# A change to a kernel

A Trainium2 kernel in raw Bass. Each change is traced through the code before it is run; then its result is given, and at the end why.

## The inputs

From the reference program:

~~~python
D_MODEL = 1024
BATCH = 1
SEQ = 1024
DEPTH = 2
DEC_BATCH = 8
DEC_SEQ = 8
PAST_LEN = 8192
PAGE_SIZE = 128
N_AB_LAYERS = (DEPTH + 1) // 2
N_CD_LAYERS = DEPTH // 2
D_A = D_MODEL // 2
CONV_A = 3
N_HEADS_B = 8
NOPE_DIM = 64
ROPE_DIM = 32
V_DIM = 64
Q_RANK = 384
KV_RANK = 256
ROPE_THETA = 10000.0
Q_BLOCK = 128
D_C = D_MODEL // 2
CONV_C = 31
D_D = D_MODEL // 2
G_D = 8
CHUNK = 128
D_FF = ((8 * D_MODEL // 3 + 255) // 256) * 256
D_IN_AB = 3 * D_A + Q_RANK + KV_RANK + ROPE_DIM
D_MIX_AB = D_A + N_HEADS_B * V_DIM
D_IN_CD = 2 * D_C + 2 * D_D
D_MIX_CD = D_C + D_D
EPS = 1e-6
NEG_INF = -1e30
SCALE_B = (NOPE_DIM + ROPE_DIM) ** -0.5
kernel_name = 'hybrid_shortconv_mla_conformer_gmlp_step'
~~~

The reference program's inputs, by name, type and shape:

~~~text
x_prompt: float32 [1, 1024, 1024]
x_sample: float32 [8, 8, 1024]
cache_ckv: float32 [1, 640, 128, 256]
cache_kpe: float32 [1, 640, 128, 32]
state_conv_a: float32 [1, 8, 2, 512]
state_conv_c: float32 [1, 8, 30, 512]
page_table: int32 [8, 64]
c_prompt: float32 [1, 1024]
c_sample: float32 [8, 1024]
w_mod: float32 [2, 1024, 6144]
b_mod: float32 [2, 6144]
norm_mix_pre: float32 [2, 1024]
norm_mix_post: float32 [2, 1024]
norm_ffn_pre: float32 [2, 1024]
norm_ffn_post: float32 [2, 1024]
w_in_ab: float32 [1, 1024, 2208]
conv_a_w: float32 [1, 3, 512]
q_norm: float32 [1, 384]
w_q_up: float32 [1, 384, 768]
kv_norm: float32 [1, 256]
w_kv_up: float32 [1, 256, 1024]
w_out_ab: float32 [1, 1024, 1024]
w_in_cd: float32 [1, 1024, 2048]
conv_c_w: float32 [1, 31, 512]
conv_c_b: float32 [1, 512]
ln_c_g: float32 [1, 512]
ln_c_b: float32 [1, 512]
ln_v_g: float32 [1, 512]
ln_v_b: float32 [1, 512]
w_spatial: float32 [1, 8, 128, 128]
b_spatial: float32 [1, 8, 128]
w_out_cd: float32 [1, 1024, 1024]
w_ffn_gate: float32 [2, 1024, 2816]
w_ffn_up: float32 [2, 1024, 2816]
w_ffn_down: float32 [2, 2816, 1024]
~~~

## The kernel

This version passes the check below. Parts that the changes do not touch are left out, as marked.

~~~python
from contextlib import ExitStack
from types import SimpleNamespace
import numpy as np
import concourse.bass as bass
from concourse import mybir
ALU = mybir.AluOpType
ACT = mybir.ActivationFunctionType
AX = mybir.AxisListType
F32 = mybir.dt.float32
F32R = mybir.dt.float32r
I32 = mybir.dt.int32
ds = bass.ds
P = 128
D = 1024
KD = D // P
# ... lines 16 to 18 left out
T = NPR + NSA
# ... lines 20 to 29 left out
FF = 2816
FG = 256
NFG = FF // FG
# ... lines 33 to 35 left out
SCALE = float(QH) ** -0.5
# ... lines 37 to 44 left out
M_SHM, M_SCM, M_GM, M_SHF, M_SCF, M_GF = 0, 8, 16, 24, 32, 40
# ... lines 46 to 53 left out
def apart(eng, passed):
    eng.sem_inc(passed, 1)
# ... lines 56 to 63 left out
def sems(nc, cm, *names):
    made = [nc.alloc_semaphore(f"{n}_{nc.next_id()}") for n in names]
    cm.owned += made
    return made
def tile(nc, cm, name, shape, dt=F32):
    return cm.enter_context(nc.sbuf_tensor(f"{name}_{nc.next_id()}", shape, dt))
def samples(ap):
    return ap[:, NPR:T].rearrange("p (b t) -> p b t", b=NB)
def stage_setup(c):
    nc = c.nc
    with Stage(nc) as cm:
# ... lines 75 to 79 left out
        loaded, ones_set, sig, act_in, turned, copied = sems(
            nc, cm, "loaded", "ones_set", "sig", "silu_c", "turned", "copied")
        block = cm.enter_context(nc.Block())
        par = [(0, 0, c.b_mod.rearrange("l (r p) -> (l r) p", p=P))]
        for r0, src in ((R_MIXPRE, c.norm_mix_pre), (R_MIXPOST, c.norm_mix_post),
                        (R_FFNPRE, c.norm_ffn_pre), (R_FFNPOST, c.norm_ffn_post),
                        (R_QN, c.q_norm), (R_KVN, c.kv_norm), (R_CB, c.conv_c_b),
                        (R_LG, c.ln_c_g), (R_LB, c.ln_c_b)):
# ... lines 88 to 92 left out
        def _(sp):
            sp.dma_start(c.cst[:, :], c.consts).then_inc(loaded, 16)
            for t, r0, src in par:
                sp.dma_start(nat[r0:r0 + src.shape[0], t, :], src).then_inc(loaded, 16)
            sp.dma_start(cn[0:1, :], c.c_prompt).then_inc(loaded, 16)
            sp.dma_start(cn[1:9, :], c.c_sample).then_inc(loaded, 16)
            sp.dma_start(san[:, :], c.state_conv_a.rearrange("l b k d -> (l b k) d")).then_inc(loaded, 16)
            sp.dma_start(scn[:, :, :], c.state_conv_c.rearrange("l (h b) k d -> (l b k) h d", h=2)
                         ).then_inc(loaded, 16)
            sp.dma_start(c.pages[:, :], c.page_table.rearrange("(o b) n -> o (b n)", o=1)).then_inc(loaded, 16)
        @block.gpsimd
        def _(pool):
            pool.memset(c.ones[:, :], 1.0).then_inc(ones_set, 1)
        @block.scalar
        def _(act):
            act.wait_ge(loaded, 16 * (n_loads))
            act.activation(csg[:, :], cn[:, :], ACT.Sigmoid).then_inc(sig, 1)
# ... lines 110 to 138 left out
def stage_modulation(c):
    nc = c.nc
    W = 512
    NPAN = 6 * D // W
    B = 3
    NGR = 2 * NPAN // B
    with Stage(nc) as cm:
        raw = [tile(nc, cm, f"w_mod{u}", [P, KD, W]) for u in range(B)]
# ... lines 147 to 150 left out
        c_hi, c_lo, hi_done, lo_done, made, copied, folded, taken, scaled, passed, pe_passed = sems(
            nc, cm, "c_hi", "c_lo", "hi_done", "lo_done", "made", "copied", "folded", "taken", "scaled", "passed",
            "pe_passed")
        block = cm.enter_context(nc.Block())
        @block.sync
        def _(sp):
            for l in range(2):
                with sp.Fori(0, NPAN // B) as i:
                    for u in range(B):
                        sp.wait_ge(lo_done, NPAN * l + B * i + u + 1)
                        apart(sp, passed)
                        sp.dma_start(raw[u][:, :, :], w_cols(c.w_mod[l], i * B * W + u * W, W)).then_inc(mod_in[u], 16)
# ... lines 163 to 174 left out
        def _(act):
            act.activation(c18[:, :, 0:9], c.cT[:, :, :], ACT.Copy).then_inc(c_hi, 1)
            def hi(i, u):
                act.wait_ge(mod_in[u], 16 * i + 16)
                act.wait_ge(made, B * i + u + 1)
                act.activation(wm[u][:, 0, :, :], raw[u][:, :, :], ACT.Copy).then_inc(hi_done, 1)
            def out(i, u):
                act.wait_ge(made, B * i + u + 4)
                act.wait_ge(folded, B * i + u + 1)
                act.activation(mt[u][:, :], c.ps[0:18, u, :], ACT.Copy).then_inc(copied, 1)
            pipeline(act, hi, 2, out)
        @block.tensor
        def _(pe):
            pe.sem_inc(made, 3)
            pe.sem_inc(folded, 3)
            pe.wait_ge(c_lo, 1)
            def products(i, u):
                pe.wait_ge(lo_done, B * i + u + 4)
# ... lines 193 to 198 left out
                ins.then_inc(made, 1)
# ... lines 200 to 209 left out
        def _(dve):
            dve.sem_inc(lo_done, 3)
            dve.sem_inc(taken, 3)
            dve.sem_inc(copied, 3)
            dve.wait_ge(c_hi, 1)
            dve.tensor_tensor(c18[:, :, 9:18], c.cT[:, :, :], c18[:, :, 0:9].bitcast(F32), ALU.subtract).then_inc(c_lo, 1)
            def lo(i, u):
                dve.wait_ge(hi_done, B * i + u + 1)
                dve.tensor_tensor(wm[u][:, 1, :, :], raw[u][:, :, :], wm[u][:, 0, :, :].bitcast(F32),
                                  ALU.subtract).then_inc(lo_done, 1)
            def bias(i, u):
# ... lines 221 to 223 left out
                dve.tensor_tensor(c.mod[:, ds(n0, 4), :], c.ps[:, B + u, 0:36].rearrange("p (n v) -> p n v", v=9),
                                  b, ALU.add).then_inc(taken, 1)
# ... lines 226 to 236 left out
def stage_load_x(c, X):
    nc = c.nc
    with Stage(nc) as cm:
        xin = [tile(nc, cm, f"x_nat{u}", [P, D]) for u in range(2)]
        xin_s = tile(nc, cm, "x_nat_s", [NSA, D])
        x_in = sems(nc, cm, "x_in0", "x_in1")
        xs_in, turned, copied = sems(nc, cm, "xs_in", "turned", "copied")
        ps = [c.ps[:, 2 * u:2 * u + 2, :].rearrange("p a (b n) -> p (a b) n", n=P) for u in range(3)]
        block = cm.enter_context(nc.Block())
        @block.sync
        def _(sp):
            sp.dma_start(xin_s[:, :], c.x_sample.rearrange("b t d -> (b t) d")).then_inc(xs_in, 16)
            with sp.Fori(0, NPR // P // 2) as i:
                for u in range(2):
                    sp.wait_ge(turned, 2 * i + u + 1)
                    sp.dma_start(xin[u][:, :], c.x_prompt[0, ds(i * 2 * P + u * P, P), :]).then_inc(x_in[u], 16)
        @block.tensor
        def _(pe):
            pe.sem_inc(turned, 2)
            with pe.Fori(0, NPR // P // 2) as i:
                for u in range(2):
                    pe.wait_ge(x_in[u], 16 * i + 16)
# ... lines 259 to 267 left out
        def _(dve):
            dve.sem_inc(copied, 2)
            with dve.Fori(0, NPR // P // 2) as i:
                for u in range(2):
                    dve.wait_ge(turned, 2 * i + u + 3)
                    dve.tensor_copy(X[:, :, ds(i * 2 * P + u * P, P)], ps[u]).then_inc(copied, 1)
            dve.wait_ge(turned, 3 + NPR // P)
            dve.tensor_copy(X[:, :, NPR:T], ps[2][:, :, 0:NSA])
def stage_store_x(c, X):
    nc = c.nc
    with Stage(nc) as cm:
        xo = [tile(nc, cm, f"y_nat{u}", [P, D]) for u in range(2)]
        y_out = sems(nc, cm, "y_out0", "y_out1")
        turned, copied = sems(nc, cm, "turned", "copied")
        block = cm.enter_context(nc.Block())
        NTL = NPR // P + 1
        @block.tensor
        def _(pe):
            for t in range(NTL):
                n = P if t < NTL - 1 else NSA
                if t >= 2:
                    pe.wait_ge(copied, t - 1)
                for k in range(KD):
                    ins = pe.transpose(c.ps[0:n, 2 * (t % 2) + k // 4, (k % 4) * P:(k % 4 + 1) * P],
                                       X[:, k, t * P:t * P + n], c.ident)
                ins.then_inc(turned, 1)
        @block.vector
        def _(dve):
            for t in range(NTL):
                n = P if t < NTL - 1 else NSA
                dve.wait_ge(turned, t + 1)
                if t >= 2:
                    dve.wait_ge(y_out[t % 2], 16 * (t // 2))
                dve.tensor_copy(xo[t % 2][0:n, :].rearrange("p (a n) -> p a n", a=2),
                                c.ps[0:n, 2 * (t % 2):2 * (t % 2) + 2, :]).then_inc(copied, 1)
        @block.sync
        def _(sp):
            for t in range(NTL):
                sp.wait_ge(copied, t + 1)
                dst = c.y_prompt[0, t * P:(t + 1) * P, :] if t < NTL - 1 else c.y_sample.rearrange("b t d -> (b t) d")
                n = P if t < NTL - 1 else NSA
                sp.dma_start(dst, xo[t % 2][0:n, :]).then_inc(y_out[t % 2], 16)
            sp.wait_ge(y_out[0], 16 * ((NTL + 1) // 2))
            sp.wait_ge(y_out[1], 16 * (NTL // 2))
def sum_quarters(pe, c, bank, sq, start, stop):
    for q in range(4):
        ins = pe.matmul(c.ps[32 * q:32 * q + 32, bank, 0:Q], c.ones[:, 0:32], sq[:, q * Q:(q + 1) * Q],
                        start=start, stop=stop, skip_group_check=True)
    return ins
def spread_quarters(pe, c, bank, packed):
    for q in range(4):
# ... lines 319 to 328 stand in the diff
        hs = tile(nc, cm, "h_samples", [P, KD, NSA])
        rs = [tile(nc, cm, f"row_scale{j}", [P, T]) for j in range(2)]
        packed = tile(nc, cm, "packed_scale", [P, Q])
        (x_in, x_out, squared, paired, summed, inverse, rooted, spread, scale_set, res_s, gated, added_dve, added_pool, pre_s, scaled,
# ... lines 333 to 345 stand in the diff
            else:
                eng.wait_ge(added_dve, k + 1 - sum(p < k for p in BY_POOL))
        def lo_set(eng, k):
            if k in BY_POOL:
                eng.wait_ge(lo_pool, BY_POOL.index(k) + 1)
            else:
                eng.wait_ge(lo_dve, k + 1 - sum(p < k for p in BY_POOL))
        @block.sync
# ... lines 354 to 359 stand in the diff
                    sp.wait_ge(added_pool, len(BY_POOL))
                sp.dma_start(spill, X[:, :, :]).then_inc(x_out, 16)
                sp.wait_ge(x_out, 16)
# ... lines 363 to 372 stand in the diff
                        added(act, k)
                    act.activation(sq[k % 4][:, :], src(k), ACT.Square, scale=D ** -0.5).then_inc(squared, 1)
                act.wait_ge(inverse, 2 * j + 2)
                act.activation(packed[:, :], packed[:, :], ACT.Sqrt).then_inc(rooted, 1)
                act.wait_ge(spread, j + 1)
                act.activation(quads(rs[j][:, :]), c.ps[:, 4 * j:4 * j + 4, 0:Q], ACT.Copy).then_inc(scale_set, 1)
            if pre:
                mb = NM * pre[0] + pre[2]
                for k in range(KD):
                    act.wait_ge(scaled, k + 1)
                    b = c.mod[:, mb + k, 0:1]
                    if k in BY_POOL:
                        act.activation(h[k % 3][:, :], h[k % 3][:, :], ACT.Identity, bias=b).then_inc(shifted, 1)
                        act.wait_ge(shifted, BY_POOL.index(k) + 1)
                        act.activation(HS[:, 0, k, 0:NPR], h[k % 3][:, :], ACT.Copy).then_inc(hi_done, 1)
                    else:
                        act.activation(HS[:, 0, k, 0:NPR], h[k % 3][:, :], ACT.Identity, bias=b).then_inc(hi_done, 1)
                act.wait_ge(pre_s, 3)
                act.activation(HS[:, 0, :, NPR:T], hs[:, :, :], ACT.Copy).then_inc(hi_done, 1)
        @block.tensor
        def _(pe):
            for j, (src, n) in enumerate(phases):
# ... lines 395 to 403 stand in the diff
        def _(dve):
            def row_scales(j):
# ... lines 406 to 412 stand in the diff
                dve.wait_ge(inverse, 2 * j + 1)
                dve.reciprocal(packed[:, :], packed[:, :]).then_inc(inverse, 1)
                dve.wait_ge(scale_set, j + 1)
            def of_samples(part, l):
                m = NM * l + part
                return c.mod[:, m:m + KD, 1:9].unsqueeze(3).broadcast_to([P, KD, NB, NT])
            def by_seq(ap):
                return ap.rearrange("p k (b t) -> p k b t", b=NB)
            if res:
                l, part = res
                m0 = NM * l + part
                row_scales(0)
# ... lines 425 to 430 stand in the diff
                    if k == 0:
# ... lines 432 to 440 stand in the diff
                j = len(phases) - 1
                row_scales(j)
                r = rs[j]
                step = Link(dve, pre_s)
                def low(k):
                    if k not in BY_POOL:
                        dve.wait_ge(hi_done, k + 1)
                        dve.scalar_tensor_tensor(out=HS[:, 1, k, 0:NPR], in0=h[k % 3][:, :], scalar=c.mod[:, mb + k, 0:1],
                                                 in1=HS[:, 0, k, 0:NPR].bitcast(F32), op0=ALU.add, op1=ALU.subtract
                                                 ).then_inc(lo_dve, 1)
                for k in range(KD):
                    if k >= 3:
                        lo_set(dve, k - 3)
                    dve.scalar_tensor_tensor(out=h[k % 3][:, :], in0=X[:, k, 0:NPR], scalar=c.mod[:, ma + k, 0:1],
# ... lines 455 to 457 left out
                    if k == 0:
                        step(dve.tensor_tensor(hs[:, :, :], X[:, :, NPR:T],
                                               r[:, NPR:T].unsqueeze(1).broadcast_to([P, KD, NSA]), ALU.mult))
                    elif k == 1:
                        step(dve.tensor_tensor(by_seq(hs[:, :, :]), by_seq(hs[:, :, :]), of_samples(p_scale, l), ALU.mult))
                    elif k == 2:
                        step(dve.tensor_tensor(by_seq(hs[:, :, :]), by_seq(hs[:, :, :]), of_samples(p_shift, l), ALU.add))
                low(KD - 1)
                dve.wait_ge(hi_done, KD + 1)
                dve.tensor_tensor(HS[:, 1, :, NPR:T], hs[:, :, :], HS[:, 0, :, NPR:T].bitcast(F32), ALU.subtract
                                  ).then_inc(lo_dve, 1)
        @block.gpsimd
        def _(pool):
            if res:
                if load is not None:
                    pool.wait_ge(x_in, 16)
                pool.wait_ge(res_s, 2)
                for k in BY_POOL:
                    pool.wait_ge(gated, k + 1)
                    pool.tensor_tensor(X[:, k, :], X[:, k, :], Y[:, k, :], ALU.add).then_inc(added_pool, 1)
            if pre:
                for k in BY_POOL:
                    pool.wait_ge(hi_done, k + 1)
                    pool.tensor_tensor(HS[:, 1, k, 0:NPR], h[k % 3][:, :], HS[:, 0, k, 0:NPR].bitcast(F32),
                                       ALU.subtract).then_inc(lo_pool, 1)
class Stream:
    def __init__(self, c, cm, K, KM=P):
        nc = c.nc
        self.c, self.K = c, K
        self.raw = [tile(nc, cm, f"w_raw{u}", [P, K, KM]) for u in range(2)]
        self.w = [tile(nc, cm, f"w_split{u}", [P, 2, K, KM], F32R) for u in range(2)]
        self.loaded = sems(nc, cm, "w_loaded0", "w_loaded1")
        self.hi_done = sems(nc, cm, "w_hi0", "w_hi1")
        self.lo_done = sems(nc, cm, "w_lo0", "w_lo1")
        self.computed, self.emptied, self.passed = sems(nc, cm, "computed", "emptied", "passed")
    def set(self, u):
        return self.c.ps[:, 4 * u:4 * u + 4, 0:Q]
    def load(self, sp, u, turn, src, m=P):
        sp.wait_ge(self.lo_done[u], turn + 1)
        apart(sp, self.passed)
        sp.dma_start(self.raw[u][:, :, 0:m], src).then_inc(self.loaded[u], 16)
    def hi(self, act, u, turn, n, m=P):
        act.wait_ge(self.loaded[u], 16 * turn + 16)
        act.wait_ge(self.computed, n + 1)
        act.activation(self.w[u][:, 0, :, 0:m], self.raw[u][:, :, 0:m], ACT.Copy).then_inc(self.hi_done[u], 1)
    def lo(self, pool, u, turn, m=P):
        pool.wait_ge(self.hi_done[u], turn + 1)
        pool.tensor_tensor(self.w[u][:, 1, :, 0:m], self.raw[u][:, :, 0:m], self.w[u][:, 0, :, 0:m].bitcast(F32),
                           ALU.subtract).then_inc(self.lo_done[u], 1)
    def start(self, pe=None, act=None, pool=None):
        if pe is not None:
            pe.sem_inc(self.computed, 2)
        if act is not None:
            act.sem_inc(self.emptied, 2)
        if pool is not None:
            pool.sem_inc(self.lo_done[0], 1)
            pool.sem_inc(self.lo_done[1], 1)
    def products(self, pe, u, turn, n, HS, m=P):
# ... lines 516 to 523 stand in the diff
                                start=(k == 0 and j == 0), stop=(k == K - 1 and j == 2))
    return ins
def w_cols(w, start, m=P):
# ... lines 527 to 537 stand in the diff
        def _(sp):
            with sp.Fori(0, NI) as i:
                for u in range(2):
                    S.load(sp, u, i, w_cols(w, i * 2 * P + u * P))
            sp.dma_start(X[:, :, :], spill).then_inc(x_in, 16)
            sp.wait_ge(x_in, 16)
        @block.gpsimd
        def _(pool):
            S.start(pool=pool)
            with pool.Fori(0, NI) as i:
                for u in range(2):
                    S.lo(pool, u, i)
        @block.tensor
        def _(pe):
            S.start(pe=pe)
            with pe.Fori(0, NI) as i:
                for u in range(2):
                    S.products(pe, u, i, 2 * i + u, HS)
        @block.scalar
        def _(act):
            S.start(act=act)
            S.hi(act, 0, 0, 0)
# ... lines 560 to 580 stand in the diff
        wd = tile(nc, cm, "wd_split", [P, 2, NF, D], F32R)
        split = [wg, wu, wd]
        sg = tile(nc, cm, "sg", [P, T])
        gu = tile(nc, cm, "gu", [P, T])
        hid = tile(nc, cm, "hid", [P, 2, NF, T], F32R)
        loaded = sems(nc, cm, "wg_in", "wu_in", "wd_in")
        hi_done = sems(nc, cm, "wg_hi", "wu_hi", "wd_hi")
# ... lines 588 to 593 stand in the diff
        def fills_before(i):
            return FIRST + PER * (i - 1)
        PLACE0 = {"g0": 0, "u0": 1, "g1": 2, "u1": 3}
        PLACE = {"g0": 0, "d": 1, "u0": 9, "g1": 10, "u1": 11}
        def at(i, what):
            if isinstance(i, int) and i == 0:
                return PLACE0[what]
# ... lines 601 to 618 stand in the diff
            if j == 0:
                eng.wait_ge(computed, at(i - 1, "g1") + 1)
            elif j == 1:
                eng.wait_ge(computed, at(i - 1, "u1") + 1)
            else:
                eng.wait_ge(computed, at(i, "d") + 8)
        def to_hi(act, j, i):
            act.wait_ge(loaded[j], 16 * i + 16)
            w_free(act, j, i)
            act.activation(split[j][:, 0, :, :], raw[j][:, :, :], ACT.Copy).then_inc(hi_done[j], 1)
        def to_lo(pool, j, i):
            pool.wait_ge(hi_done[j], i + 1)
            pool.tensor_tensor(split[j][:, 1, :, :], raw[j][:, :, :], split[j][:, 0, :, :].bitcast(F32),
                               ALU.subtract).then_inc(lo_done[j], 1)
        @block.gpsimd
# ... lines 634 to 640 stand in the diff
                to_lo(pool, 0, i)
                to_lo(pool, 1, i)
                to_lo(pool, 2, i)
        @block.scalar
        def _(act):
            def sigmoid(i, f):
                n = at(i, f"g{f}")
                act.wait_ge(computed, n + 1)
                act.wait_ge(gated, 2 * i + f + 1)
                act.activation(quads(sg[:, :]), sets[0], ACT.Sigmoid).then_inc(sig_done, 1)
# ... lines 651 to 658 stand in the diff
            to_hi(act, 0, 1)
            hidden_hi(0, 1)
            to_hi(act, 1, 1)
            def step(i, last):
                sigmoid(i, 0)
                to_hi(act, 2, i)
                hidden_hi(i, 0)
                sigmoid(i, 1)
                if not last:
                    to_hi(act, 0, i + 1)
                hidden_hi(i, 1)
                if not last:
                    to_hi(act, 1, i + 1)
            with act.Fori(1, NFG - 1) as i:
                step(i, False)
            step(NFG - 1, True)
        @block.tensor
        def _(pe):
            def free_set(n):
                if isinstance(n, int) and n < 2:
                    return
                pe.wait_ge(emptied, n - 1)
            def gate(i, f):
                n = at(i, f"g{f}")
                free_set(n)
                pe.wait_ge(lo_done[0], i + 2)
                three_pass(pe, c.ps, 0, wg, HS, KD, f * P, P).then_inc(computed, 1)
            def up(i, f):
                n = at(i, f"u{f}")
                free_set(n)
                pe.wait_ge(lo_done[1], i + 2)
                three_pass(pe, c.ps, 4, wu, HS, KD, f * P, P).then_inc(computed, 1)
            def down(i, n0, b0):
                pe.wait_ge(hid_lo, 2 * i + 2)
                pe.wait_ge(lo_done[2], i + 2)
# ... lines 694 to 700 stand in the diff
            with pe.Fori(1, NFG) as i:
                gate(i, 0)
                down(i - 1, at(i, "d"), 1)
                up(i, 0)
                gate(i, 1)
                up(i, 1)
# ... lines 707 to 712 stand in the diff
            def gate(i, f):
                dve.wait_ge(sig_done, 2 * i + f + 1)
                dve.tensor_tensor(quads(sg[:, :]), quads(sg[:, :]), sets[0], ALU.mult).then_inc(emptied, 1)
            def up(i, f):
                n = at(i, f"u{f}")
                dve.wait_ge(computed, n + 1)
                dve.wait_ge(emptied, at(i, f"g{f}") + 1)
                dve.tensor_tensor(quads(gu[:, :]), quads(sg[:, :]), sets[1], ALU.mult).then_inc(gated, 1)
            def lower(i, f):
                dve.wait_ge(hid_hi, 2 * i + f + 1)
                dve.sem_inc(emptied, 1)
                dve.tensor_tensor(hid[:, 1, f, :], gu[:, :], hid[:, 0, f, :].bitcast(F32), ALU.subtract).then_inc(hid_lo, 1)
            def down(n0, b0):
                for d in range(KD):
                    dve.wait_ge(computed, n0 + d + 1)
                    dve.tensor_tensor(quads(Y[:, d, :]), quads(Y[:, d, :]), sets[(b0 + d) % 2], ALU.add).then_inc(emptied, 1)
# ... lines 729 to 731 left out
            gate(0, 0)
            up_and_lower(0, 0)
            gate(0, 1)
            up_and_lower(0, 1)
            with dve.Fori(1, NFG) as i:
                gate(i, 0)
# ... lines 738 to 742 left out
def stage_ab_in(c, HS, ya, cq, ckv, kq):
    nc = c.nc
    w = c.w_in_ab[0]
    with Stage(nc) as cm:
        S = Stream(c, cm, KD)
# ... lines 748 to 751 left out
        conv_step, got_z, made_ya, last_set, last_turned, last_out, stored = sems(
            nc, cm, "conv_step", "got_z", "made_ya", "last_set", "last_turned", "last_out", "stored")
        block = cm.enter_context(nc.Block())
# ... lines 755 to 757 left out
        def _(sp):
            with sp.Fori(0, 2) as i:
                for s in range(6):
                    S.load(sp, s % 2, 3 * i + s // 2, w_cols(w, i * 2 * P + (order[s % 3] * DA + (s // 3) * P)))
            for s, col in enumerate(tail):
                S.load(sp, s % 2, 6 + s // 2, w_cols(w, col))
            sp.wait_ge(last_out, 1)
            sp.dma_start(c.new_a_p[0, 0], last_t[0:2, :]).then_inc(stored, 16)
            sp.dma_start(c.new_a_s[0].rearrange("b k d -> (b k) d"), last_t[2:18, :]).then_inc(stored, 16)
            sp.wait_ge(stored, 32)
        @block.gpsimd
        def _(pool):
            S.start(pool=pool)
            with pool.Fori(0, 2) as i:
                for s in range(6):
                    S.lo(pool, s % 2, 3 * i + s // 2)
            for s in range(len(tail)):
                S.lo(pool, s % 2, 6 + s // 2)
        @block.tensor
        def _(pe):
# ... lines 778 to 784 left out
            pe.wait_ge(S.emptied, 20)
# ... lines 786 to 789 left out
        def _(act):
# ... lines 791 to 793 left out
            def empty(n, u, dst, lo=0, hi=P):
                act.wait_ge(S.computed, n + 3)
                act.activation(quads(dst), S.set(u)[lo:hi], ACT.Copy).then_inc(S.emptied, 1)
# ... lines 797 to 812 left out
        def _(dve):
            dve.sem_inc(got_z, 1)
            dve.sem_inc(made_ya, 1)
            STEPS = 5
            def conv(i, e):
# ... lines 818 to 821 left out
                dve.wait_ge(S.emptied, 6 * i + 3 * e + 4)
# ... lines 823 to 835 left out
                dve.wait_ge(S.emptied, 6 * i + 3 * e + 5)
                dve.tensor_tensor(ya[:, ds(j, 1), :], to[:, None, :], y[:, None, :], ALU.mult).then_inc(made_ya, 1)
                dve.wait_ge(made_ya, j + 2)
                dve.sem_inc(conv_step, 1)
# ... lines 840 to 842 left out
            dve.sem_inc(last_set, 2)
            dve.wait_ge(last_turned, 1)
            dve.tensor_copy(last_t[:, :], c.ps[0:18, 0, 0:DA]).then_inc(last_out, 1)
def stage_ab_norms(c, ya, cq, ckv, kq, cos, sin, ctok):
    nc = c.nc
    with Stage(nc) as cm:
        sq = [tile(nc, cm, f"squares{u}", [P, T]) for u in range(3)]
# ... lines 850 to 854 left out
        tables, swapped, rope_step, turned, copied, stored, squared, summed, inverse, rooted, spread, scale_set, normed = sems(
            nc, cm, "tables", "swapped", "rope_step", "turned", "copied", "stored", "squared", "summed", "inverse",
            "rooted", "spread", "scale_set", "normed")
        block = cm.enter_context(nc.Block())
# ... lines 859 to 862 left out
        def _(sp):
            sp.dma_start(cos[64:96, :], c.rope[0]).then_inc(tables, 16)
            sp.dma_start(sin[64:96, :], c.rope[1]).then_inc(tables, 16)
            sp.wait_ge(copied, NTL)
            sp.dma_start(c.new_ckv_p[0, 0].rearrange("(t p) r -> p t r", p=P), ct[:, :, :]).then_inc(stored, 16)
            sp.dma_start(c.new_kpe_p[0, 0].rearrange("(t p) r -> p t r", p=P), kt[:, 0:NTL - 1, :]).then_inc(stored, 16)
            sp.dma_start(c.new_ckv_s[0].rearrange("b t r -> (b t) r"), ctok[:, :]).then_inc(stored, 16)
            sp.dma_start(c.new_kpe_s[0].rearrange("b t r -> (b t) r"), kt[0:NSA, NTL - 1, :]).then_inc(stored, 16)
            sp.wait_ge(stored, 64)
        @block.scalar
        def _(act):
            for n, (src, k, width, _r, _j) in enumerate(parts):
                if n >= 3:
                    act.wait_ge(summed, n - 2)
                act.activation(sq[n % 3][:, :], src[:, k, :], ACT.Square, scale=width ** -0.5).then_inc(squared, 1)
            act.wait_ge(inverse, 2)
            act.activation(packed[:, :, :], packed[:, :, :], ACT.Sqrt).then_inc(rooted, 1)
            for j in range(2):
                act.wait_ge(spread, j + 1)
                act.activation(quads(rs[j][:, :]), c.ps[:, 4 - 4 * j:8 - 4 * j, 0:Q], ACT.Copy).then_inc(scale_set, 1)
# ... lines 883 to 907 left out
        def _(dve):
# ... lines 909 to 918 left out
            def norm(n):
                src, k, _w, row, j = parts[n]
# ... lines 921 to 934 left out
def stage_attention(c, cq, ckv, kq, cos, sin, yb, qlat, qpe):
    nc = c.nc
    NQ = NPR // P
    with Stage(nc) as cm:
# ... lines 939 to 956 left out
        block = cm.enter_context(nc.Block())
        sc = [c.ps[:, 2 * u:2 * u + 2, :].rearrange("p a n -> p (a n)") for u in range(2)]
# ... lines 959 to 1045 left out
        def _(act):
            def exp(i, e, b):
# ... lines 1048 to 1052 left out
                act.activation(pr[b % 2][:, 0:n], sc[b % 2][:, 0:n], ACT.Exp, bias=st[b % 2][:, 1:2],
                               scale=SCALE, accum_out=st[b % 2][:, 2:3]).then_inc(exped, 1)
# ... lines 1055 to 1131 left out
    R = NH * NT
# ... lines 1133 to 1162 left out
        block = cm.enter_context(nc.Block())
# ... lines 1164 to 1421 left out
        (hi_done, lo_done) = sems(nc, cm, "hi_done", "lo_done")
        block = cm.enter_context(nc.Block())
        @block.scalar
        def _(act):
            for k in range(KD):
                act.activation(HS[:, 0, k, :], parts[k // KA][:, k % KA, :], ACT.Copy).then_inc(hi_done, 1)
        @block.vector
        def _(dve):
            for k in range(KD):
                dve.wait_ge(hi_done, k + 1)
                dve.tensor_tensor(HS[:, 1, k, :], parts[k // KA][:, k % KA, :], HS[:, 0, k, :].bitcast(F32),
                                  ALU.subtract).then_inc(lo_done, 1)
# ... lines 1434 to 1437 left out
        S = Stream(c, cm, KD)
# ... lines 1439 to 1445 left out
        block = cm.enter_context(nc.Block())
# ... lines 1447 to 1463 left out
        def _(pool):
            S.start(pool=pool)
            with pool.Fori(0, 2 * KA) as i:
                for u in range(2):
                    S.lo(pool, u, i)
        @block.tensor
        def _(pe):
            S.start(pe=pe)
            with pe.Fori(0, 2 * KA) as i:
                for u in range(2):
                    S.products(pe, u, i, 2 * i + u, HS)
            pe.wait_ge(S.emptied, 4 * KA + 2)
            pe.wait_ge(got_z, 2 * KA + 4)
            for k in range(KA):
                ins = pe.transpose(c.ps[0:H0 + NSA, 0, k * P:(k + 1) * P], last[:, k, :], c.ident)
            ins.then_inc(turned, 1)
# ... lines 1480 to 1545 left out
def stage_cd_norms(c, yc, U, V, HS):
# ... lines 1547 to 1549 left out
    with ExitStack() as sc:
# ... lines 1551 to 1553 left out
        with Stage(nc) as cm:
# ... lines 1555 to 1560 left out
            sq = [tile(nc, cm, f"squares{u}", [P, T]) for u in range(2)]
# ... lines 1562 to 1573 left out
            def _(sp):
                sp.dma_start(wn[:, :, :], c.w_spatial[0].rearrange("g t s -> t g s")).then_inc(w_in, 16)
                sp.dma_start(gb[:, 0, :], c.ln_v_g.partition_broadcast(P).rearrange("q l d -> q (l d)")).then_inc(w_in, 16)
                sp.dma_start(gb[:, 1, :], c.ln_v_b.partition_broadcast(P).rearrange("q l d -> q (l d)")).then_inc(w_in, 16)
                sp.wait_ge(v_set, NTL)
                sp.dma_start(c.new_v_s[0].rearrange("b t d -> (b t) d"), vn[0:NSA, NTL - 1, :]).then_inc(stored, 16)
                sp.wait_ge(stored, 16)
# ... lines 1581 to 1612 left out
            def _(act):
# ... lines 1614 to 1628 left out
                for t, n in enumerate(rows):
                    act.activation(vn[0:n, t, :], vn[0:n, t, :], ACT.Identity, bias=nmr[0:n, t:t + 1],
                                   scale=rstd[0:n, t:t + 1]).then_inc(v_normed, 1)
# ... lines 1632 to 1638 left out
            def _(dve):
# ... lines 1640 to 1652 left out
                dve.tensor_scalar(packed[:, :], c.ps[:, 7, 0:Q], EPS, None, ALU.add).then_inc(inverse, 1)
# ... lines 1654 to 1680 left out
                for k in range(KA):
                    dve.wait_ge(sig_done, k + 1)
                    dve.scalar_tensor_tensor(out=yc[:, k, :], in0=yc[:, k, :], scalar=c.par[:, 1, R_LB + k:R_LB + k + 1],
                                             in1=sq[k % 2][:, :], op0=ALU.add, op1=ALU.mult).then_inc(gated, 1)
            @block.gpsimd
            def _(pool):
                for t, n in enumerate(rows):
                    pool.wait_ge(v_scaled, t + 1)
                    pool.tensor_tensor(vn[0:n, t, :], vn[0:n, t, :], gb[0:n, 1, :], ALU.add).then_inc(v_set, 1)
        with Stage(nc) as cm:
            bias = tile(nc, cm, "b_sp", [P, KA, P])
            b_in, made, biased, gated, y_hi, y_lo, u_hi, u_lo = sems(
# ... lines 1693 to 1696 left out
            def _(sp):
                for g in range(GD):
                    e = VD * (g % 2)
                    sp.dma_start(bias[e:e + VD, g // 2, :], c.b_spatial[0, g:g + 1, :].partition_broadcast(VD)
                                 .rearrange("q a t -> q (a t)")).then_inc(b_in, 16)
            @block.tensor
            def _(pe):
                for t, n in enumerate(rows):
                    if t == NTL - 1:
                        pe.wait_ge(gated, 1)
# ... lines 1707 to 1711 left out
                    ins.then_inc(made, 1)
            @block.scalar
            def _(act):
                for k in range(KA):
                    act.activation(HS[:, 0, k, :], yc[:, k, :], ACT.Copy).then_inc(y_hi, 1)
                act.wait_ge(gated, ALL)
                for k in range(KA):
                    act.activation(HS[:, 0, KA + k, :], U[:, k, :], ACT.Copy).then_inc(u_hi, 1)
            @block.gpsimd
            def _(pool):
                for k in range(KA):
                    pool.wait_ge(y_hi, k + 1)
                    pool.tensor_tensor(HS[:, 1, k, :], yc[:, k, :], HS[:, 0, k, :].bitcast(F32), ALU.subtract
                                       ).then_inc(y_lo, 1)
                pool.wait_ge(u_hi, 1)
                pool.tensor_tensor(HS[:, 1, KA, :], U[:, 0, :], HS[:, 0, KA, :].bitcast(F32), ALU.subtract
                                   ).then_inc(u_lo, 1)
            @block.vector
            def _(dve):
                dve.wait_ge(b_in, 16 * GD)
                for t in range(NTL):
                    dve.wait_ge(made, t + 1)
                    if t < NTL - 1:
                        sv = c.ps[:, t, :].rearrange("p (k t) -> p k t", k=KA)
                        dve.tensor_tensor(sv, sv, bias[:, :, :], ALU.add).then_inc(biased, 1)
                        dve.wait_ge(biased, t + 1)
                        u = U[:, :, t * P:(t + 1) * P]
                        dve.tensor_tensor(u, u, sv, ALU.mult).then_inc(gated, 1)
                    else:
                        for k in range(KA):
                            sv = c.ps[:, 0, k * NSA:(k + 1) * NSA].rearrange("p (b t) -> p b t", b=NB)
                            bb = bias[:, k, 0:NT].unsqueeze(1).broadcast_to([P, NB, NT])
                            dve.tensor_tensor(sv, sv, bb, ALU.add).then_inc(biased, 1)
                            dve.wait_ge(biased, t + k + 1)
                            u = samples(U[:, k, :])
                            dve.tensor_tensor(u, u, sv, ALU.mult).then_inc(gated, 1)
# ... lines 1748 to 1751 left out
def build(nc, a, o):
# ... lines 1753 to 1755 left out
    spill = nc.dram_tensor("x_spill", (P, KD, T), F32).ap()
    with ExitStack() as cm:
        c.ps = cm.enter_context(nc.psum_tensor("ps", [P, 8, 512], F32))
# ... lines 1759 to 1766 left out
        c.Y = tile(nc, cm, "Y", [P, KD, T])
# ... lines 1768 to 1778 left out
        HS = tile(nc, cm, "HS", [P, 2, KD, T], F32R)
        with ExitStack() as sc:
            X = tile(nc, sc, "X_first", [P, KD, T])
            stage_load_x(c, X)
            stage_norms(c, X, HS, pre=(0, M_SCM, M_SHM), spill=spill)
        with ExitStack() as sc:
            ya = c.Y[:, 0:KA, :]
            cq = c.Y[:, KA:KA + 3, :]
            ckv = tile(nc, sc, "ckv", [P, 2, T])
            kq = c.Y[:, KA + 3, :]
            stage_ab_in(c, HS, ya, cq, ckv, kq)
            yb = tile(nc, sc, "yb", [P, KA, T])
            qlat = tile(nc, sc, "q_lat", [P, 2, NB, NH, NT])
            qpe = tile(nc, sc, "q_pe", [P, NB, NH, NT])
            ctok = tile(nc, sc, "ckv_tok_s", [NSA, KR])
            c.wkv_all = tile(nc, sc, "wkv_all", [P, 2, NH * P])
            with ExitStack() as tables:
# ... lines 1796 to 1801 left out
        finish_layer(c, HS, spill, 0, c.w_out_ab[0])
        yc = c.Y[:, 0:KA, :]
        U = c.Y[:, KA:KD, :]
        with ExitStack() as sc:
            V = tile(nc, sc, "V", [P, KA, T])
            stage_cd_in(c, HS, yc, U, V)
            stage_cd_norms(c, yc, U, V, HS)
# ... lines 1809 to 1819 stand in the diff
            stage_norms(c, X, HS, res=(l, M_GF), pre=(1, M_SCM, M_SHM), load=spill, spill=spill)
        else:
            stage_norms(c, X, HS, res=(l, M_GF), load=spill)
            stage_store_x(c, X)
def shape_constants():
    k = np.zeros((P, NC), np.float32)
# ... lines 1826 to 1865 left out
~~~

## The check

Each version is built for the chip and then run in the instruction-level simulator with its race detector on. The run must end, and the outputs must be finite and agree with the reference within bounds. A version can fail by a data race, a semaphore race, a deadlock, NaN or inf, wrong values, a read of memory that it has not written, or a refusal by the build. The simulator fills memory that was never written with NaN and refuses most reads of bytes that still belong to an earlier tile.

## Change 1, to the kernel above

~~~diff
--- before.py
+++ after.py
@@ -319,10 +319,10 @@
         ins = pe.matmul(c.ps[:, bank + q, 0:Q], c.first_rows[32 * q:32 * q + 32, :], packed[32 * q:32 * q + 32, :],
                         start=True, stop=True)
     return ins
-def stage_norms(c, X, HS, res=None, pre=None, load=None, spill=None):
+def stage_norms(c, X, HS, res=None, pre=None, load=None, spill=None, total=None, ahead=None):
     nc = c.nc
     Y = c.Y
-    BY_POOL = (1, 4, 6)
+    BY_POOL = (0, 2, 4, 6)
     with Stage(nc) as cm:
         sq = [tile(nc, cm, f"squares{u}", [P, T]) for u in range(4)]
         h = [tile(nc, cm, f"h{u}", [P, NPR]) for u in range(3)]
@@ -333,13 +333,15 @@
          shifted, hi_done, lo_dve, lo_pool) = sems(
             nc, cm, "x_in", "x_out", "squared", "paired", "summed", "inverse", "rooted", "spread", "scale_set", "res_samples", "gated", "added_dve",
             "added_pool", "pre_samples", "scaled", "shifted", "hi_done", "lo_dve", "lo_pool")
+        (ahead_in,) = sems(nc, cm, "ahead_in")
         block = cm.enter_context(nc.Block())
         phases = []
         if res:
-            phases.append((lambda k: Y[:, k, :], 2))
+            phases.append((lambda k: Y[:, k, :], 2 if total is None else KD))
         if pre:
             phases.append((lambda k: X[:, k, :], 1 if res else 2))
         groups = [KD // n for _, n in phases]
+        made = [0, KD if total is None else 0]
         def added(eng, k):
             if k in BY_POOL:
                 eng.wait_ge(added_pool, BY_POOL.index(k) + 1)
@@ -354,6 +356,9 @@
         def _(sp):
             if load is not None:
                 sp.dma_start(X[:, :, :], load).then_inc(x_in, 16)
+            if ahead is not None:
+                sp.dma_start(ahead[0][:, :, :], ahead[1]).then_inc(ahead_in, 16)
+                sp.wait_ge(ahead_in, 16)
             if spill is not None:
                 if res:
                     sp.wait_ge(added_dve, KD - len(BY_POOL))
@@ -363,10 +368,10 @@
         @block.scalar
         def _(act):
             for j, (src, n) in enumerate(phases):
-                for k in range(KD):
+                for k in range(KD if n < KD else 0):
                     held = sum(groups[:j]) + k // n - 4 // n
                     if j > 0 and k < 4:
-                        held = groups[0] - 2 + k // 2
+                        held = groups[0] - 2 + k // 2 if total is None else -1
                     if held >= 0:
                         act.wait_ge(summed, held + 1)
                     if j == 1 and res:
@@ -395,9 +400,9 @@
                 for g in range(groups[j]):
                     if n == 2:
                         pe.wait_ge(paired, sum(groups[:j]) + g + 1)
-                    else:
-                        pe.wait_ge(squared, KD * j + g + 1)
-                    sum_quarters(pe, c, 4 * j, sq[g * n % 4], g == 0, g == groups[j] - 1).then_inc(summed, 1)
+                    elif n == 1:
+                        pe.wait_ge(squared, made[j] + g + 1)
+                    sum_quarters(pe, c, 4 * j, sq[g * n % 4] if n < KD else total, g == 0, g == groups[j] - 1).then_inc(summed, 1)
                 pe.wait_ge(rooted, j + 1)
                 spread_quarters(pe, c, 4 * j, packed).then_inc(spread, 1)
         @block.vector
@@ -406,7 +411,7 @@
                 if phases[j][1] == 2:
                     for g in range(groups[j]):
                         a = 2 * g % 4
-                        dve.wait_ge(squared, KD * j + 2 * g + 2)
+                        dve.wait_ge(squared, made[j] + 2 * g + 2)
                         dve.tensor_tensor(sq[a][:, :], sq[a][:, :], sq[a + 1][:, :], ALU.add).then_inc(paired, 1)
                 dve.wait_ge(summed, sum(groups[:j + 1]))
                 dve.tensor_scalar(packed[:, :], c.ps[:, 4 * j, 0:Q], EPS, None, ALU.add).then_inc(inverse, 1)
@@ -425,6 +430,10 @@
                 step = Link(dve, res_s)
                 ys = Y[:, :, NPR:T]
                 step(dve.tensor_tensor(ys, ys, rs[0][:, NPR:T].unsqueeze(1).broadcast_to([P, KD, NSA]), ALU.mult))
+                def add(k):
+                    if k not in BY_POOL:
+                        dve.wait_ge(gated, k + 1)
+                        dve.tensor_tensor(X[:, k, :], X[:, k, :], Y[:, k, :], ALU.add).then_inc(added_dve, 1)
                 for k in range(KD):
                     dve.scalar_tensor_tensor(out=Y[:, k, 0:NPR], in0=Y[:, k, 0:NPR], scalar=c.mod[:, m0 + k, 0:1],
                                              in1=rs[0][:, 0:NPR], op0=ALU.mult, op1=ALU.mult).then_inc(gated, 1)
@@ -432,9 +441,9 @@
                         step(dve.tensor_tensor(by_seq(ys), by_seq(ys), of_samples(part, l), ALU.mult))
                         if load is not None:
                             dve.wait_ge(x_in, 16)
-                    dve.wait_ge(gated, k + 1)
-                    if k not in BY_POOL:
-                        dve.tensor_tensor(X[:, k, :], X[:, k, :], Y[:, k, :], ALU.add).then_inc(added_dve, 1)
+                    if k > 0:
+                        add(k - 1)
+                add(KD - 1)
             if pre:
                 l, p_scale, p_shift = pre
                 ma, mb = NM * l + p_scale, NM * l + p_shift
@@ -516,8 +525,8 @@
         pe.wait_ge(self.lo_done[u], turn + 2)
         pe.wait_ge(self.emptied, n + 1)
         three_pass(pe, self.c.ps, 4 * u, self.w[u], HS, self.K, 0, m).then_inc(self.computed, 1)
-def three_pass(pe, ps, bank, w, HS, K, col, m):
-    for k in range(K):
+def three_pass(pe, ps, bank, w, HS, K, col, m, k0=0, k1=None):
+    for k in range(k0, K if k1 is None else k1):
         for j, (a, b) in enumerate(((0, 0), (0, 1), (1, 0))):
             for q in range(4):
                 ins = pe.matmul(ps[0:m, bank + q, 0:Q], w[:, a, k, col:col + m], HS[:, b, k, q * Q:(q + 1) * Q],
@@ -527,11 +536,12 @@
     return w.rearrange("(k p) n -> p k n", p=P)[:, :, ds(start, m)]
 def quads(ap):
     return ap.rearrange("p (q n) -> p q n", q=4)
-def stage_out_proj(c, HS, w, X, spill):
+def stage_out_proj(c, HS, w, X, spill, total):
     nc = c.nc
     with Stage(nc) as cm:
         S = Stream(c, cm, KD)
-        (x_in,) = sems(nc, cm, "x_in")
+        sq = [tile(nc, cm, f"square{u}", [P, T]) for u in range(2)]
+        x_in, squared, added = sems(nc, cm, "x_in", "squared", "added")
         block = cm.enter_context(nc.Block())
         NI = KD // 2
         @block.sync
@@ -560,21 +570,32 @@
             S.hi(act, 1, 0, 1)
             def empty(i, u):
                 act.wait_ge(S.computed, 2 * i + u + 3)
-                act.activation(quads(c.Y[:, ds(2 * i + u, 1), :].rearrange("p a t -> p (a t)")), S.set(u),
-                               ACT.Copy).then_inc(S.emptied, 1)
+                act.activation(quads(c.Y[:, ds(2 * i + u, 1), :].rearrange("p a t -> p (a t)")), S.set(u), ACT.Copy)
+                act.wait_ge(added, 2 * i + u + 1)
+                act.activation(quads(sq[u][:, :]), S.set(u), ACT.Square, scale=D ** -0.5).then_inc(squared, 1)
+                act.wait_ge(squared, 2 * i + u + 1)
+                act.sem_inc(S.emptied, 1)
             with act.Fori(0, NI - 1) as i:
                 for u in range(2):
                     empty(i, u)
                     S.hi(act, u, i + 1, 2 * i + 2 + u)
             for u in range(2):
                 empty(NI - 1, u)
-def stage_ffn(c, HS, l):
+        @block.vector
+        def _(dve):
+            dve.memset(total[:, :], 0.0).then_inc(added, 2)
+            with dve.Fori(0, NI) as i:
+                for u in range(2):
+                    dve.wait_ge(squared, 2 * i + u + 1)
+                    dve.wait_ge(added, 2 * i + u + 2)
+                    dve.tensor_tensor(total[:, :], total[:, :], sq[u][:, :], ALU.add).then_inc(added, 1)
+def stage_ffn(c, HS, l, wg_raw):
     nc = c.nc
     wg_d, wu_d, wd_d = c.w_ffn_gate[l], c.w_ffn_up[l], c.w_ffn_down[l]
     Y = c.Y
     NF = FG // P
     with Stage(nc) as cm:
-        raw = [tile(nc, cm, "wg_raw", [P, KD, FG]), tile(nc, cm, "wu_wd_raw", [P, KD, FG])]
+        raw = [wg_raw, tile(nc, cm, "wu_wd_raw", [P, KD, FG])]
         raw.append(raw[1][:, :, :].rearrange("p k n -> p (k n)").rearrange("p (k n) -> p k n", k=NF))
         wg = tile(nc, cm, "wg_split", [P, 2, KD, FG], F32R)
         wu = tile(nc, cm, "wu_split", [P, 2, KD, FG], F32R)
@@ -588,6 +609,8 @@
         lo_done = sems(nc, cm, "wg_lo", "wu_lo", "wd_lo")
         computed, emptied, zeroed, sig_done, gated, hid_hi, hid_lo, passed = sems(
             nc, cm, "computed", "emptied", "zeroed", "sig_done", "gated", "hid_hi", "hid_lo", "passed")
+        half_hi, half_lo = sems(nc, cm, "half_hi", "half_lo")
+        HALF = KD // 2
         block = cm.enter_context(nc.Block())
         sets = [c.ps[:, 0:4, 0:Q], c.ps[:, 4:8, 0:Q]]
         PER, FIRST = 12, 4
@@ -601,18 +624,23 @@
             return i * PER + (PLACE[what] + FIRST - PER)
         @block.sync
         def _(sp):
-            with sp.Fori(0, NFG) as i:
+            def load(i, j):
+                if j == 0:
+                    sp.wait_ge(lo_done[0], i + 1)
+                elif j == 1:
+                    sp.wait_ge(lo_done[2], i + 1)
+                else:
+                    sp.wait_ge(lo_done[1], i + 2)
+                apart(sp, passed)
+                src = (w_cols(wg_d, i * FG, FG), w_cols(wu_d, i * FG, FG),
+                       wd_d[ds(i * FG, FG), :].rearrange("(k p) n -> p k n", p=P))[j]
+                sp.dma_start(raw[j][:, :, :], src).then_inc(loaded[j], 16)
+            sp.sem_inc(loaded[0], 16)
+            load(0, 1)
+            load(0, 2)
+            with sp.Fori(1, NFG) as i:
                 for j in range(3):
-                    if j == 0:
-                        sp.wait_ge(lo_done[0], i + 1)
-                    elif j == 1:
-                        sp.wait_ge(lo_done[2], i + 1)
-                    else:
-                        sp.wait_ge(lo_done[1], i + 2)
-                    apart(sp, passed)
-                    src = (w_cols(wg_d, i * FG, FG), w_cols(wu_d, i * FG, FG),
-                           wd_d[ds(i * FG, FG), :].rearrange("(k p) n -> p k n", p=P))[j]
-                    sp.dma_start(raw[j][:, :, :], src).then_inc(loaded[j], 16)
+                    load(i, j)
         def w_free(eng, j, i):
             if isinstance(i, int) and i == 0:
                 return
@@ -634,7 +662,9 @@
         def _(pool):
             for j in range(3):
                 pool.sem_inc(lo_done[j], 1)
-            to_lo(pool, 0, 0)
+            pool.wait_ge(hi_done[0], 1)
+            pool.tensor_tensor(wg[:, 1, HALF:KD, :], wg_raw[:, HALF:KD, :], wg[:, 0, HALF:KD, :].bitcast(F32),
+                               ALU.subtract).then_inc(lo_done[0], 1)
             to_lo(pool, 1, 0)
             to_lo(pool, 2, 0)
             with pool.Fori(1, NFG) as i:
@@ -651,8 +681,10 @@
             def hidden_hi(i, f):
                 act.wait_ge(gated, 2 * i + f + 2)
                 act.activation(hid[:, 0, f, :], gu[:, :], ACT.Copy).then_inc(hid_hi, 1)
-            for j in range(3):
-                to_hi(act, j, 0)
+            act.activation(wg[:, 0, 0:HALF, :], wg_raw[:, 0:HALF, :], ACT.Copy).then_inc(half_hi, 1)
+            act.activation(wg[:, 0, HALF:KD, :], wg_raw[:, HALF:KD, :], ACT.Copy).then_inc(hi_done[0], 1)
+            to_hi(act, 1, 0)
+            to_hi(act, 2, 0)
             sigmoid(0, 0)
             hidden_hi(0, 0)
             sigmoid(0, 1)
@@ -694,7 +726,10 @@
                 for d in range(KD):
                     free_set(n0 + d)
                     three_pass(pe, c.ps, 4 * ((b0 + d) % 2), wd, hid, NF, d * P, P).then_inc(computed, 1)
-            gate(0, 0)
+            pe.wait_ge(half_lo, 1)
+            three_pass(pe, c.ps, 0, wg, HS, KD, 0, P, 0, HALF)
+            pe.wait_ge(lo_done[0], 2)
+            three_pass(pe, c.ps, 0, wg, HS, KD, 0, P, HALF).then_inc(computed, 1)
             up(0, 0)
             gate(0, 1)
             up(0, 1)
@@ -707,6 +742,9 @@
             down(NFG - 1, fills_before(NFG), 0)
         @block.vector
         def _(dve):
+            dve.wait_ge(half_hi, 1)
+            dve.tensor_tensor(wg[:, 1, 0:HALF, :], wg_raw[:, 0:HALF, :], wg[:, 0, 0:HALF, :].bitcast(F32),
+                              ALU.subtract).then_inc(half_lo, 1)
             dve.memset(Y[:, :, :], 0.0).then_inc(zeroed, 1)
             dve.sem_inc(gated, 1)
             dve.wait_ge(zeroed, 1)
@@ -1809,11 +1847,16 @@
         finish_layer(c, HS, spill, 1, c.w_out_cd[0])
 def finish_layer(c, HS, spill, l, w_out):
     nc = c.nc
+    ffn = ExitStack()
+    wg_raw = tile(nc, ffn, f"wg_raw{l}", [P, KD, FG])
     with ExitStack() as sc:
         X = tile(nc, sc, f"X_mix{l}", [P, KD, T])
-        stage_out_proj(c, HS, w_out, X, spill)
-        stage_norms(c, X, HS, res=(l, M_GM), pre=(l, M_SCF, M_SHF), spill=spill)
-    stage_ffn(c, HS, l)
+        total = tile(nc, sc, f"y_squares{l}", [P, T])
+        stage_out_proj(c, HS, w_out, X, spill, total)
+        stage_norms(c, X, HS, res=(l, M_GM), pre=(l, M_SCF, M_SHF), spill=spill, total=total,
+                    ahead=(wg_raw, w_cols(c.w_ffn_gate[l], 0, FG)))
+    stage_ffn(c, HS, l, wg_raw)
+    ffn.close()
     with ExitStack() as sc:
         X = tile(nc, sc, f"X_ffn{l}", [P, KD, T])
         if l == 0:
~~~

### Trace

1. The diff in order.
- `stage_norms` gains `total` and `ahead`; `BY_POOL` becomes (0, 2, 4, 6).
- Semaphore `ahead_in` is added; phase 0 may have n = KD; `made` gives the base of `squared` waits.
- SP loads `ahead[0]` before the spill. ACT, PE and DVE counts follow n and `made`.
- DVE's residual adds are delayed one trip through `add(k)`.
- `three_pass` gets a k range.
- `stage_out_proj`: tiles `sq`, semaphores `squared` and `added`, ACT Square after Copy, a DVE block that sums into `total`.
- `stage_ffn`: `wg_raw` comes from outside and its first fill is not loaded here; SP's first trip is peeled; group 0 of `wg` is split between DVE (lower half, `half_lo`) and Pool (upper half, `lo_done[0]`); PE's first gate is split.
- `finish_layer` allocates `wg_raw` and `total` and passes them on.

2. `BY_POOL` counts. Could the new set miscount? `added` for k = 1 gives 2 - 1 = 1, k = 3 gives 4 - 2 = 2, k = 7 gives 8 - 4 = 4. Pool indices 0..3 want 1..4. The spill waits KD - 4 = 4 and `len(BY_POOL)` = 4. `lo_set` uses the same arithmetic: before DVE rewrites h[0] at k = 3 it waits `lo_pool` 1, which Pool raises after its read for k = 0. The counts agree.

3. Residual adds. Pool at k = 0 waits `res_s` 2 and `gated` 1, so it sees both sample multiplies and the prompt product. DVE's `add(k)` waits `gated` k + 1. Its sample columns come from the second `step`; `Link` is in left-out lines. `step` receives an instruction already emitted, and the earlier code added k = 0 directly after that call with only a `gated` wait and, with `load`, one on `x_in`. The delayed adds come later than that, so the move brings no new exposure.

4. Norms with `total`. Groups are [1, 8] and `made` is [0, 0]. ACT emits no squares for j = 0. For j = 1, k = 0..3 have held -1; k = 4 gives 1 + 4 - 4 = 1, waiting `summed` 2, which is the sum of sq[0]. k = 7 waits 5, the sum of sq[3]. PE waits `squared` 1..8. DVE waits `summed` 1 and then 9. Without `total`, `made[1]` is 8 as before. The first sum has start and stop both true on bank 0. These close.

5. Output projection, fill n = 2i + u. `added` is 2 after the memset. n = 0: ACT waits 1, Square raises `squared` to 1, DVE waits 1 and `added` 2, then raises it to 3. n = 2: ACT waits 3, so add 0 has read sq[0]. n = 7: ACT waits 8, add 5 done; DVE waits 9. No cycle: ACT needs only add n - 2, and that needs an older Square. `then_inc(added, 2)` on a compute instruction is unusual; the Trainium skill's overview says compute semaphores go by 1, without stating a refusal of another amount.

6. Is the PSUM set freed too early, since the Copy carries no increment now? Copy and Square sit on ACT's strict FIFO, ACT waits for Square's `squared`, and only then raises `S.emptied`. The Trainium skill's PSUM page calls ScalarE's queue strict FIFO; Square follows Copy over the same banks. The set appears freed after both reads. `total` is complete at the stage end, before the norms read it.

7. Space. With T = 1088, norms hold HS 69632, X and Y 69632, total 4352, wg_raw 8192, stage tiles 41536: 193344 bytes. The FFN holds HS 69632, Y 34816, raws 16384, splits 49152, sg and gu 8704, hid 17408: 196096, the same as before the change. The new norms stay below that already accepted peak, and the releases are nested.

8. FFN, first gate values. ACT writes hi of k 0..3, raising `half_hi`, then of k 4..7, raising `hi_done[0]` to 1. DVE waits `half_hi` 1, writes lo 0..3, `half_lo` 1. Pool waits `hi_done[0]` 1, writes lo 4..7, `lo_done[0]` 1 + 1 = 2. PE waits `half_lo` 1, multiplies 0..3, then waits `lo_done[0]` 2 and multiplies 4..7. start is set only for k = 0, stop only for k = 7. The product reads written operands.

9. `loaded[0]`: SP adds 16 by hand, the fill of trip 1 adds 16, and ACT's `to_hi(act, 0, 1)` waits 16 + 16 = 32. The order on SP gives only that sequence. The Trainium skill's DMA page wants such a semaphore at 0 at first DMA use; nothing printed shows the simulator enforcing this.

10. Who may overwrite `wg_raw`? At i = 1, j = 0, SP runs `sp.wait_ge(lo_done[0], i + 1)`, that is 2, and then starts the DMA into `raw[0]`, all eight k. The value 2 comes from Pool's tensor_tensor on `wg_raw[:, HALF:KD, :]`. Before the change that instruction read the whole tile. Now DVE also reads: `dve.tensor_tensor(wg[:, 1, 0:HALF, :], wg_raw[:, 0:HALF, :], ...)`, and it announces itself only by `half_lo`.

11. Does another path order DVE's read before that DMA? SP's earlier waits are `lo_done[2]` 1 (the preset) and `lo_done[1]` 2 (Pool's `to_lo(pool, 1, 0)`). Pool's instructions up to there wait `hi_done[0]` 1 and `hi_done[1]` 1. ACT's instructions up to there wait `loaded[1]` 16; `w_free` returns at once for i = 0. `half_hi` goes from ACT to DVE, not back. `half_lo` is awaited by PE alone, and PE's `computed` reaches neither Pool nor ACT before `hi_done[1]`; ACT's first wait on it is in `sigmoid(0, 0)`, later. So no chain leads from DVE's read to SP's fill. In time DVE probably finishes first, since SP also passes the two other fills, but that is duration and not an order.

12. Would the lo planes have the same gap? `to_hi(act, 0, 1)` waits `computed` for g1 of trip 0, behind PE's `half_lo` wait; Pool's later rewrite follows `hi_done[0]` 2. These are ordered, though this guard sits after the DMA and does not protect `wg_raw`.

13. Forecast. The counts, values and space hold. The remaining fault is the DMA of the second gate group into `wg_raw[:, 0:HALF, :]`, unordered against DVE's read of those bytes on every schedule. A detector that follows semaphores should report it as a data race in the first FFN. The doubts are the increment of 2 and the preset `loaded[0]`, both less certain.

Verdict before the run: it fails with a data race (chance of passing: 12 in 100).

### Result

The version failed with a data race.

~~~text
RaceCondition: Single-core race (core 0)
WRITE(wg_raw0_6124) without proper synchronization with prior op READ(wg_raw0_6124) which is DVE instruction #1744, but this WRITE is only synchronized with DVE instructions through #1743. The current op is SDMA packets on HWDGE queue of SP (qSPDynamicHW) engines 0,1,2,3,4,5,6,7,8,9,10,11,12,13,14,15 (#620 on engine 0).
Prior Instruction I-8208 : DVE TensorTensor wait:S[half_hi_6818]>=1 out=[dt.float32r@wg_split_6795_set+2048:[[4096, 128], [1, 1024]]] in=[dt.float32@wg_raw0_6124_set:[[2048, 128], [1, 1024]], dt.float32@wg_split_6795_set:[[4096, 128], [1, 1024]]] op=AluOpType.subtract  update:S[half_lo_6819]++1
Current Instruction I-6843 :  SP DMACopy out=[dt.float32@wg_raw0_6124_set:[[2048, 128], [256, 8], [1, 256]], R64[SP_bcreg0_lo:SP_bcreg0_hi]] in=[dt.float32@w_ffn_gate_in_set:R[SP_tmp_6841][[2816, 128], [360448, 8], [1, 256]], R64[SP_bcreg0_lo:SP_bcreg0_hi]] queue=qSPDynamicHW mode=Copy oob_is_err=True cce_op=AluOpType.bypass single_packet=False ant_dge_precooked=True  update:S[wg_in_6801]+=16
~~~

## Trying a fix

Steps 10 and 11 found this. The WRITE is SP's I-6843 into `wg_raw0_6124`; the READ is DVE #1744 (I-8208), announced only by `half_lo`, while SP is synchronized with DVE through #1743. SP must wait for `half_lo` before its first refill of `raw[0]`.

~~~diff
--- before.py
+++ after.py
@@ -639,4 +639,5 @@
             load(0, 1)
             load(0, 2)
+            sp.wait_ge(half_lo, 1)
             with sp.Fori(1, NFG) as i:
                 for j in range(3):
~~~

The wait puts DVE's read before every loop fill of `raw[0]`; later fills follow Pool's whole-tile reads. `half_lo` rises once, after `half_hi`, which ACT raises without waiting on SP, so no cycle forms and no count or space changes. `wg_split` is already guarded through PE's `computed`. The open risk is something later, such as the preset of `loaded[0]` or the layer-1 norms with `load`; their counts close. Chance of passing: 88 in 100.

The patched version passed the check.

The run confirms the patch under this check; the patched version was not run on a chip. It cures the fault and adds only the order that was missing: SP cannot issue the trip-1 fill of `raw[0]` until DVE's lower half is done. The split, the preloaded first fill and SP's peeled trip all stay. A wait for `half_lo` in Pool before it raises `lo_done[0]` to 2 should order it too; it was not run.

## Why change 1 failed

The deciding rule is the checker's, as its message shows: a write must be ordered after every earlier read of its bytes. A semaphore raised by a reader on one engine says nothing of a reader on another engine, unless the one that raises it first waited for the other. In the passing kernel Pool's `to_lo(pool, 0, 0)` read the whole tile before raising `lo_done[0]`, so one wait covered all of Pool's read. Nothing in the code orders the two on a chip either, so wrong low weights are possible there.

The trace in hindsight. The forecast was right, and steps 10 and 11 decided it. The version was built and ran, so space is settled. Step 3 rested in part on left-out `Link` lines. The doubts on the increment of 2 and the preset `loaded[0]` are settled for this check: the patched version keeps both and passes.

To carry over. When one engine's read of a staging buffer is split between two engines, check that the wait before the next DMA into that buffer covers the completion of both readers, not only the one that kept the old semaphore.
